# Gate phase reworked to keep the sigmoid, the gated embedding and, in the first layer, the new residual in the PSUM bank, with the semaphores between ScalarE and VectorE redrawn

A Trainium2 kernel in raw Bass, reviewed for correctness before it was run.

## The reference

~~~python
import math
import jax, jax.numpy as jnp
from jax import lax
import numpy as np
D_MODEL = 1024
BATCH = 1
SEQ = 512
DEPTH = 2
CHUNK = 64
N_MIXERS = 2
N_A = (DEPTH + 1) // 2
N_B = DEPTH // 2
N_HEADS_A = 16
HEAD_DIM_A = D_MODEL // N_HEADS_A
Q_BLOCK = 128
D_RNN = D_MODEL
N_BLOCKS_B = 8
BLOCK_B = D_RNN // N_BLOCKS_B
CONV_B = 4
LRU_C = 8.0
D_FF = 2816
CONV_F = 3
D_PLE = 256
LN_EPS = 1e-5
ALPHA = (2.0 * DEPTH) ** 0.25
BETA = (8.0 * DEPTH) ** -0.25
kernel_name = "fox_rglru_deepnorm_convffn_hybrid"
def layer_norm(x, g, b):
    xf = x.astype(jnp.float32)
    mu = jnp.mean(xf, axis=-1, keepdims=True)
    xc = xf - mu
    var = jnp.mean(xc * xc, axis=-1, keepdims=True)
    y = xc * lax.rsqrt(var + LN_EPS) * g.astype(jnp.float32) + b.astype(jnp.float32)
    return y.astype(x.dtype)
def causal_dwconv(x, w, b):
    k, c = w.shape
    y = lax.conv_general_dilated(
        x, w[:, None, :].astype(x.dtype), window_strides=(1,), padding=[(k - 1, 0)],
        dimension_numbers=("NWC", "WIO", "NWC"), feature_group_count=c)
    return y + b.astype(x.dtype)
def forgetting_attention(x, w_in, b_f, w_out):
    bsz, s, _ = x.shape
    h, dh = N_HEADS_A, HEAD_DIM_A
    proj = x @ w_in
    q, k, v, fg = jnp.split(proj, [D_MODEL, 2 * D_MODEL, 3 * D_MODEL], axis=-1)
    q = q.reshape(bsz, s, h, dh).transpose(0, 2, 1, 3)
    k = k.reshape(bsz, s, h, dh).transpose(0, 2, 1, 3)
    v = v.reshape(bsz, s, h, dh).transpose(0, 2, 1, 3)
    log_f = jax.nn.log_sigmoid((fg + b_f).astype(jnp.float32))
    c = jnp.cumsum(log_f, axis=1).transpose(0, 2, 1)
    n_blk = s // Q_BLOCK
    qb = q.reshape(bsz, h, n_blk, Q_BLOCK, dh).transpose(2, 0, 1, 3, 4)
    cb = c.reshape(bsz, h, n_blk, Q_BLOCK).transpose(2, 0, 1, 3)
    pos_k = jnp.arange(s)
    scale = 1.0 / math.sqrt(dh)
    def one_block(args):
        q_i, c_i, i = args
        logits = jnp.einsum("bhqd,bhkd->bhqk", q_i, k).astype(jnp.float32) * scale
        logits = logits + c_i[..., None] - c[:, :, None, :]
        pos_q = i * Q_BLOCK + jnp.arange(Q_BLOCK)
        mask = pos_k[None, :] <= pos_q[:, None]
        logits = jnp.where(mask, logits, -jnp.inf)
        probs = jax.nn.softmax(logits, axis=-1)
        return jnp.einsum("bhqk,bhkd->bhqd", probs.astype(v.dtype), v)
    o = lax.map(one_block, (qb, cb, jnp.arange(n_blk)))
    o = o.transpose(1, 0, 3, 2, 4).reshape(bsz, s, D_MODEL)
    return o @ w_out
def rglru_block(x, w_in, conv_w, conv_b, w_a, b_a, w_i, b_i, lam, w_out):
    bsz, s, _ = x.shape
    proj = x @ w_in
    xb, gb = jnp.split(proj, [D_RNN], axis=-1)
    xb = causal_dwconv(xb, conv_w, conv_b)
    xh = xb.reshape(bsz, s, N_BLOCKS_B, BLOCK_B)
    r = jax.nn.sigmoid(jnp.einsum("bsnc,ncd->bsnd", xh, w_a) + b_a).reshape(bsz, s, D_RNN)
    ig = jax.nn.sigmoid(jnp.einsum("bsnc,ncd->bsnd", xh, w_i) + b_i).reshape(bsz, s, D_RNN)
    log_a = -LRU_C * r.astype(jnp.float32) * jax.nn.softplus(-lam.astype(jnp.float32))
    a = jnp.exp(log_a)
    mult = jnp.sqrt(-jnp.expm1(2.0 * log_a))
    u = mult * (ig * xb).astype(jnp.float32)
    def combine(left, right):
        a1, b1 = left
        a2, b2 = right
        return a1 * a2, a2 * b1 + b2
    _, hseq = lax.associative_scan(combine, (a, u), axis=1)
    y = hseq.astype(x.dtype) * jax.nn.gelu(gb)
    return y @ w_out
def conv_ffn(x, w_up, conv_w, conv_b, w_down):
    hdn = x @ w_up
    hdn = causal_dwconv(hdn, conv_w, conv_b)
    val, gate = jnp.split(hdn, [D_FF], axis=-1)
    return (jax.nn.gelu(gate) * val) @ w_down
def setup_inputs(seed: int = 0) -> dict:
    key = jax.random.key(seed)
    ks = jax.random.split(key, 32)
    f32 = jnp.float32
    nrm = lambda k, shape, sc: jax.random.normal(k, shape, f32) * sc
    x = nrm(ks[0], (BATCH, SEQ, D_MODEL), 1.0)
    p = nrm(ks[1], (DEPTH, BATCH, SEQ, D_PLE), 1.0)
    col_scale = jnp.concatenate([
        jnp.ones((2 * D_MODEL,), f32),
        jnp.full((D_MODEL,), BETA, f32),
        jnp.full((N_HEADS_A,), 0.1, f32)])
    a_w_in = nrm(ks[2], (N_A, D_MODEL, 3 * D_MODEL + N_HEADS_A), D_MODEL ** -0.5) * col_scale
    a_b_f = jnp.linspace(1.0, 6.0, N_HEADS_A, dtype=f32)[None, :] + nrm(ks[3], (N_A, N_HEADS_A), 0.1)
    a_w_out = nrm(ks[4], (N_A, D_MODEL, D_MODEL), D_MODEL ** -0.5 * BETA)
    b_w_in = nrm(ks[5], (N_B, D_MODEL, 2 * D_RNN), D_MODEL ** -0.5)
    b_conv_w = nrm(ks[6], (N_B, CONV_B, D_RNN), CONV_B ** -0.5)
    b_conv_b = nrm(ks[7], (N_B, D_RNN), 0.02)
    b_w_a = nrm(ks[8], (N_B, N_BLOCKS_B, BLOCK_B, BLOCK_B), BLOCK_B ** -0.5)
    b_b_a = nrm(ks[9], (N_B, N_BLOCKS_B, BLOCK_B), 0.02)
    b_w_i = nrm(ks[10], (N_B, N_BLOCKS_B, BLOCK_B, BLOCK_B), BLOCK_B ** -0.5)
    b_b_i = nrm(ks[11], (N_B, N_BLOCKS_B, BLOCK_B), 0.02)
    a_pow_c = jax.random.uniform(ks[12], (N_B, D_RNN), f32, 0.9, 0.999)
    a_base = a_pow_c ** (1.0 / LRU_C)
    b_lam = jnp.log(a_base) - jnp.log1p(-a_base)
    b_w_out = nrm(ks[13], (N_B, D_RNN, D_MODEL), D_RNN ** -0.5 * BETA)
    f_w_up = nrm(ks[14], (DEPTH, D_MODEL, 2 * D_FF), D_MODEL ** -0.5)
    f_conv_w = nrm(ks[15], (DEPTH, CONV_F, 2 * D_FF), CONV_F ** -0.5)
    f_conv_b = nrm(ks[16], (DEPTH, 2 * D_FF), 0.02)
    f_w_down = nrm(ks[17], (DEPTH, D_FF, D_MODEL), D_FF ** -0.5 * BETA)
    ln1_g = 1.0 + nrm(ks[18], (DEPTH, D_MODEL), 0.02)
    ln1_b = nrm(ks[19], (DEPTH, D_MODEL), 0.02)
    ln2_g = 1.0 + nrm(ks[20], (DEPTH, D_MODEL), 0.02)
    ln2_b = nrm(ks[21], (DEPTH, D_MODEL), 0.02)
    ple_w = nrm(ks[22], (DEPTH, D_PLE, D_MODEL), D_PLE ** -0.5 * BETA)
    ple_gate_w = nrm(ks[23], (DEPTH, D_MODEL, D_MODEL), D_MODEL ** -0.5)
    ple_gate_b = nrm(ks[24], (DEPTH, D_MODEL), 0.02)
    return {"x": x, "p": p,
            "a_w_in": a_w_in, "a_b_f": a_b_f, "a_w_out": a_w_out,
            "b_w_in": b_w_in, "b_conv_w": b_conv_w, "b_conv_b": b_conv_b,
            "b_w_a": b_w_a, "b_b_a": b_b_a, "b_w_i": b_w_i, "b_b_i": b_b_i,
            "b_lam": b_lam, "b_w_out": b_w_out,
            "f_w_up": f_w_up, "f_conv_w": f_conv_w, "f_conv_b": f_conv_b, "f_w_down": f_w_down,
            "ln1_g": ln1_g, "ln1_b": ln1_b, "ln2_g": ln2_g, "ln2_b": ln2_b,
            "ple_w": ple_w, "ple_gate_w": ple_gate_w, "ple_gate_b": ple_gate_b}
def reference(x, p, a_w_in, a_b_f, a_w_out,
              b_w_in, b_conv_w, b_conv_b, b_w_a, b_b_a, b_w_i, b_b_i, b_lam, b_w_out,
              f_w_up, f_conv_w, f_conv_b, f_w_down,
              ln1_g, ln1_b, ln2_g, ln2_b,
              ple_w, ple_gate_w, ple_gate_b):
    for i in range(DEPTH):
        j = i // N_MIXERS
        if i % N_MIXERS == 0:
            m = forgetting_attention(x, a_w_in[j], a_b_f[j], a_w_out[j])
        else:
            m = rglru_block(x, b_w_in[j], b_conv_w[j], b_conv_b[j], b_w_a[j], b_b_a[j],
                            b_w_i[j], b_b_i[j], b_lam[j], b_w_out[j])
        x = layer_norm(ALPHA * x + m, ln1_g[i], ln1_b[i])
        ff = conv_ffn(x, f_w_up[i], f_conv_w[i], f_conv_b[i], f_w_down[i])
        x = layer_norm(ALPHA * x + ff, ln2_g[i], ln2_b[i])
        gate = jax.nn.sigmoid(x @ ple_gate_w[i] + ple_gate_b[i])
        x = x + gate * (p[i] @ ple_w[i])
    return x
_drawn_inputs = setup_inputs
def setup_inputs(seed=0):
    import zlib
    import numpy as np
    out = dict(_drawn_inputs(seed))
    spreads = {}
    factors = {'b_conv_b': 2.724, 'b_b_a': 64.0, 'b_b_i': 52.981, 'f_conv_b': 6.27, 'ple_gate_b': 8.0}
    for name, (base, spread) in spreads.items():
        noise = np.random.default_rng([zlib.crc32(name.encode()), seed]).standard_normal(out[name].shape)
        drawn = base * np.exp(spread * noise) if base else spread * noise
        out[name] = __import__('jax').numpy.asarray(drawn.astype(out[name].dtype))
    for name, factor in factors.items():
        out[name] = (out[name] * factor).astype(out[name].dtype)
    return out
~~~

## The kernel before

This version passed the check below.

Parts that the change does not touch are left out, as marked.

~~~python
from contextlib import ExitStack
import concourse.bass as bass
from concourse import mybir
F32 = mybir.dt.float32
F32R = mybir.dt.float32r
BF16 = mybir.dt.bfloat16
ALU = mybir.AluOpType
ACT = mybir.ActivationFunctionType
AX_X = mybir.AxisListType.X
P = 128
SEQ = 512
D_MODEL = 1024
DEPTH = 2
HEADS = 16
HEAD_DIM = D_MODEL // HEADS
D_FF = 2816
D_PLE = 256
CONV_F = 3
CONV_B = 4
LN_EPS = 1e-5
ALPHA = (2.0 * DEPTH) ** 0.25
KT = D_MODEL // P
FT = D_FF // P
PAIRS = HEADS // 2
PLE_TILES = D_PLE // P
QT = SEQ // P
UNIT = KT * P
OUT_TOGETHER = 5
SHIFT_TILES = 3
SLOTS = 4
TURN_AT = 2
FIRST_AT = (1, 1, 4, 5, 6)
SECOND_AT = (0, 1, 3, 4, 5)
GATES_AT = (1, 4)
PARTS_AT = 4
PLE_AT = (1, 3)
EMB_READ = (0, 3, 5, 6, 7, 8, 8, 8, 8, 8)
MASKED = -3.0e38
LOG1P_TERMS = [1.0 / (2 * n + 1) for n in range(9)]
COLS = {}
# ... lines 41 to 51 left out
N_COLS = _columns()
# ... lines 53 to 87 left out
def hybrid_trunk_kernel(nc, xT, pT, w_square, w_down, w_forget, b_forget, w_lru, columns, outT):
    phases = plan()
    with ExitStack() as ctx:
        def sem(name):
            return ctx.enter_context(nc.semaphore(name))
        start = (nc.sbuf_base + 63) // 64 * 64
        size = 207 * 1024
        ctx.enter_context(nc.sbuf_tensor("arena", [P, size // 4], F32))
# ... lines 96 to 128 left out
        tmp_at = at[0]
        tmp = place("tmp", [P, 4, SEQ], F32)
        p_in = place("p_in", [P, PLE_TILES, SEQ], F32, [x_hi_at])
        a = [tmp_at]
# ... lines 133 to 173 left out
        a = [next_at]
        next_hi = place("next_hi", [P, KT, SEQ], F32R, a)
        next_lo = place("next_lo", [P, KT, SEQ], F32R, a)
        banks = [ctx.enter_context(nc.psum_tensor(f"bank{n}", [P, SEQ], F32)) for n in range(8)]
        c_dram = nc.dram_tensor("forget_rows", (HEADS, 2, SEQ), F32, kind="Internal").ap()
        unit_loaded = [sem(f"unit_loaded{s}") for s in range(SLOTS)]
        unit_split = sem("unit_split")
        unit_used = sem("unit_used")
        x_loaded = [sem(f"x_loaded{n}") for n in range(KT // 2)]
        fg_w_loaded, cols_loaded = sem("fg_w_loaded"), sem("cols_loaded")
        consts_set = sem("consts_set")
        x_hi_ready, x_lo_ready = sem("x_hi_ready"), sem("x_lo_ready")
        mix_hi_ready, mix_lo_ready = sem("mix_hi_ready"), sem("mix_lo_ready")
        fg_done, fg_chan, fg_turned, fg_abs, fg_exp, fg_steps, fg_summed, fg_rows = (
            sem(n) for n in ("fg_done", "fg_chan", "fg_turned", "fg_abs", "fg_exp", "fg_steps", "fg_summed",
                             "fg_rows"))
        fg_stored, row_loaded = sem("fg_stored"), sem("row_loaded")
        q_read, q_ready, kv_read, k_ready = sem("q_read"), sem("q_ready"), sem("kv_read"), sem("k_ready")
        vt_done, vt_read = sem("vt_done"), sem("vt_read")
        s_done, max_ready, exp_ready, probs_ready = (sem("s_done"), sem("max_ready"), sem("exp_ready"),
                                                     sem("probs_ready"))
        pt_done, pt_read, pv_done = sem("pt_done"), sem("pt_read"), sem("pv_done")
        o_read = sem("o_read")
        tile_read = {n: sem(f"{n}_read") for n in phases if n not in ("qkv", "rgx", "rgg")}
        part_sum, shift_done, shift_ready, parts_ready, sum_ready, mean_done, var_done, var_ready = (
            sem(n) for n in ("part_sum", "shift_done", "shift_ready", "parts_ready", "sum_ready", "mean_done",
                             "var_done", "var_ready"))
        dev_ready, diag_ready, spread_done, scaled = (
            sem(n) for n in ("dev_ready", "diag_ready", "spread_done", "scaled"))
        dist_ready, square_done = sem("dist_ready"), sem("square_done")
        conv_first, conv_done, gelu_done, h_ready, h_hi_ready, h_lo_ready = (
            sem(n) for n in ("conv_first", "conv_done", "gelu_done", "h_ready", "h_hi_ready", "h_lo_ready"))
        p_loaded, p_hi_ready, p_lo_ready, gated, emb_added = (
            sem(n) for n in ("p_loaded", "p_hi_ready", "p_lo_ready", "gated", "emb_added"))
        lru_w_loaded = sem("lru_w_loaded")
        lam_exp, lam_abs = sem("lam_exp"), sem("lam_abs")
        rg_first, rg_conv, rg_gates, rg_sig, rg_input, rg_sqrt, rg_state, rg_gelu, rg_y = (
            sem(n) for n in ("rg_first", "rg_conv", "rg_gates", "rg_sig", "rg_input", "rg_sqrt", "rg_state",
                             "rg_gelu", "rg_y"))
        emb_done = sem("emb_done")
        stored = sem("stored")
        block = ctx.enter_context(nc.Block())
        def unit_start(widths, r):
            return sum(widths[:r % 3])
        def one(t, m):
            return t[:, m, :] if isinstance(m, int) else t[:, bass.ds(m, 1), :].rearrange("p a n -> p (a n)")
        def next_tiles(r):
            return ((), (0,), (1,), (2, 3))[r]
        @block.sync
        def _(sp):
            for n in range(KT // 4):
                sp.dma_start(x[:, 2 * n:2 * n + 2, :], xT[:, 2 * n:2 * n + 2, :]).then_inc(x_loaded[n], 16)
            square_first = [0]
            for name, ph in phases.items():
                base = square_first[0]
                n = len(ph.slots)
                with sp.Fori(0, ph.iters) as i:
                    for r, s in enumerate(ph.slots):
                        sp.wait_ge(unit_split, ph.slot_free(i, r))
                        w = ph.widths[r]
                        if name.startswith("down"):
                            c = unit_start(ph.widths, r)
                            src = w_down[bass.ds(i * (n // 3) + (int(name[-1]) * KT + r // 3), 1), :, c:c + w]
                        elif name in ("rgx", "rgg"):
                            at_unit = base + (r // 2) * 4 + r % 2 + (2 if name == "rgg" else 0)
                            src = w_square[bass.ds(i * 2 * n + at_unit, 1), :, :]
                        else:
                            src = w_square[bass.ds(i * n + (base + r), 1), :, :]
                        sp.dma_start(stage[:, s, 0:w],
                                     src.rearrange("a p n -> (a p) n")).then_inc(unit_loaded[s], 16)
                if name == "gate0":
                    sp.wait_ge(unit_used, phases["down0"].done(KT // 2 - 1, 5))
                    sp.dma_start(w_ai[:], w_lru.rearrange("m p n -> p m n")).then_inc(lru_w_loaded, 16)
                if name == "rgg":
                    square_first[0] += 2 * ph.iters * n
                elif name != "rgx" and not name.startswith("down"):
                    square_first[0] += ph.iters * n
            for m in range(KT):
                sp.wait_ge(emb_added, 4 + KT + m + 1)
                sp.dma_start(outT[m], x[:, m, :]).then_inc(stored, 16)
            sp.wait_ge(stored, 16 * KT)
        @block.gpsimd
        def _(pool):
            pool.sem_inc(unit_split, SLOTS)
            pool.memset(waiter[:], 0.0)
            pool.memset(shift_of[:], 1.0 / (SHIFT_TILES * P))
            pool.memset(mean_of[:], 1.0 / D_MODEL)
            pool.memset(less_shift[:], -1.0 / P)
            pool.memset(ident[:], 1.0)
            pool.memset(ident_bf[:], 1.0)
            pool.memset(mask_bf[:], 0.0)
            pool.memset(up_to[:], 1.0)
            pool.drain()
            pool.memset(q_a[HEAD_DIM:HEAD_DIM + 2, :, :].bitcast(F32), 1.0)
            pool.drain()
            for m in (ident, ident_bf):
                pool.affine_select(out=m[:], in_=m[:], compare_op=ALU.is_equal, fill=0.0, base=0,
                                   pattern=[[-1, P]], channel_multiplier=1)
            pool.affine_select(out=up_to[:, 0:P], in_=up_to[:, 0:P], compare_op=ALU.is_ge, fill=0.0, base=0,
                               pattern=[[1, P]], channel_multiplier=-1)
            pool.affine_select(out=mask_bf[:], in_=mask_bf[:], compare_op=ALU.is_ge, fill=MASKED, base=0,
                               pattern=[[-1, P]], channel_multiplier=1)
            pool.drain()
            pool.sem_inc(consts_set, 1)
            for ph in phases.values():
                with pool.Fori(0, ph.iters) as i:
                    for r, s in enumerate(ph.slots):
# ... lines 281 to 284 left out
                        pool.drain()
                        pool.tensor_scalar(w_hi[:, s, 0:w], stage[:, s, 0:w], 1.0, 0.0, ALU.mult, ALU.add)
                        pool.drain()
                        pool.tensor_tensor(w_lo[:, s, 0:w], stage[:, s, 0:w], w_hi[:, s, 0:w].bitcast(F32),
                                           ALU.subtract).then_inc(unit_split, 1)
        @block.tensor
        def _(pe):
            pe.sem_inc(unit_used, SLOTS)
            def unit_ready(ph, i, r):
                pe.wait_ge(unit_split, ph.done(i, r))
            def three(out, s, c, m_hi, m_lo, first, last):
                pe.matmul(out, w_hi[:, s, c:c + P], m_hi, start=first, stop=False)
                pe.matmul(out, w_hi[:, s, c:c + P], m_lo, start=False, stop=False)
                return pe.matmul(out, w_lo[:, s, c:c + P], m_hi, start=False, stop=last)
            def whole_tile(ph, i, r, bank, hi, lo, beside={}):
                unit_ready(ph, i, r)
# ... lines 301 to 308 left out
            def token_sums(c, src, weights, start, stop):
                for t in range(QT):
                    mm = pe.matmul(banks[6][:, c + t:c + t + 1], src[:, t * P:(t + 1) * P], weights,
                                   start=start and t == 0, stop=stop, skip_group_check=True)
                return mm
            def norm_parts(n, step):
                if step == 0:
# ... lines 316 to 355 left out
            S_AT = [(3, 384), (4, 0), (3, 0), (2, 0)]
# ... lines 357 to 374 left out
            PT_AT = [(5, 0), (6, 0), (5, 0), (5, 256)]
# ... lines 376 to 403 left out
            def head(j, h, at):
# ... lines 405 to 410 left out
                return {k: (lambda todo=todo: [step() for step in todo]) for k, todo in beside.items()}
            pe.wait_ge(x_lo_ready, KT)
            project(0, 0, 0, {1: turn_forget})
            project(0, 1, 1, {3: sum_forget})
# ... lines 415 to 424 left out
            EARLY_OUT = [(k, r) for r in range(3) for k in range(KT - 1)]
# ... lines 426 to 441 left out
            def square_phase(name, hi, lo, hi_ready, lo_ready, count, together, wide, between=None,
# ... lines 443 to 449 left out
                for k, r, part in steps:
                    if (k, r) in started:
                        continue
                    if k == 0 and part == high:
                        unit_ready(ph, 0, r)
                        pe.wait_ge(tile_read[name], r + 1)
                        if bank_free is not None:
                            bank_free(r)
                    if (k, part) not in waited:
                        waited.add((k, part))
                        pe.wait_ge(hi_ready if part == high else lo_ready, count + k + 1)
                    s, c = ph.slots[r], k * P
                    if part == high:
# ... lines 463 to 470 left out
                with pe.Fori(1, ph.iters) as i:
                    for r in range(4):
                        pe.wait_ge(tile_read[name], i * 4 + (r + 1))
                        whole_tile(ph, i, r, r, hi, lo, beside_last if r == 3 else {})
            def down_tile(name, layer, i, half, beside={}):
                ph = phases[name]
                pe.wait_ge(tile_read[name], i * 2 + (half + 1))
                k = 0
                for part in range(3):
# ... lines 480 to 494 left out
            def ple_tiles(name, layer, a, b):
                ph = phases[name]
                for m in range(a, b):
                    r, c = m // 4, m % 4
                    if c == 0:
                        unit_ready(ph, 0, r)
                    pe.wait_ge(p_lo_ready, (layer + 1) * 2)
                    if m >= 4:
                        pe.wait_ge(tile_read[name], m - 3)
                    for k in range(PLE_TILES):
                        mm = three(banks[2 + m % 4][:], ph.slots[r], (c * 2 + k) * P, p_hi[:, k, :], p_lo[:, k, :],
# ... lines 506 to 510 left out
                if b == KT:
                    pe.wait_ge(tile_read[name], KT - 2)
            def rest_of_layer(layer):
                square_phase(f"out{layer}", mix_hi, mix_lo, mix_hi_ready, mix_lo_ready, layer * KT,
# ... lines 515 to 519 left out
                square_phase(f"up{layer}", x_hi, x_lo, x_hi_ready, x_lo_ready, (layer * 3 + 1) * KT, KT, 3)
                pe.wait_ge(tile_read[f"up{layer}"], 4 + 2 * FT - 2)
                down_rounds(f"down{layer}", layer, 0, KT // 4)
                norm_shift(2 * layer + 1)
# ... lines 524 to 546 left out
            def rg_tile(name, m, bank, beside={}):
                whole_tile(phases[name], m // 4, m % 4, bank, next_hi, next_lo, beside)
            pe.wait_ge(tile_read["gate0"], 4 + KT)
            pe.wait_ge(x_lo_ready, 3 * KT + 1)
            rg_tile("rgx", 0, 0, {k: (lambda k=k: pe.wait_ge(x_lo_ready, 3 * KT + k + 2)) for k in range(KT - 1)})
            rg_tile("rgx", 1, 1)
            pe.wait_ge(lru_w_loaded, 16)
# ... lines 554 to 562 left out
            for m in range(2, KT):
                if m < 6:
                    pe.wait_ge(rg_sig, KT - 1 if m < 4 else KT)
                    pe.wait_ge(rg_input, KT - 1 if m < 4 else KT)
                else:
                    pe.wait_ge(rg_state, m + 1)
# ... lines 569 to 571 left out
        def _(dve):
# ... lines 573 to 588 left out
            def norm_tile(n, m):
                xm = x[:, m, :]
                dve.tensor_tensor(dist[:, m % 2, :], xm, shift[:], ALU.subtract).then_inc(dist_ready, 1)
            def layer_norm(n, layer, g):
                def center(m):
# ... lines 594 to 602 left out
                dve.tensor_tensor(norm_stat[:, QT:2 * QT], banks[6][:, QT:2 * QT], norm_stat[:, 0:QT],
                                  ALU.subtract).then_inc(var_ready, 1)
                dve.wait_ge(dev_ready, n + 1)
                dve.reciprocal(norm_stat[:, 0:QT], norm_stat[:, QT:2 * QT])
# ... lines 607 to 614 left out
                for m in range(KT + 1):
# ... lines 616 to 619 left out
                    if m > 0:
                        dve.wait_ge(x_hi_ready, (x_round[0] * KT) + m)
                        dve.tensor_tensor(x_lo[:, m - 1, :], x[:, m - 1, :], x_hi[:, m - 1, :].bitcast(F32),
                                          ALU.subtract).then_inc(x_lo_ready, 1)
                    if m + 4 < KT:
                        center(m + 4)
# ... lines 626 to 628 left out
            def residual_phase(name, n, per_round, units):
                ph = phases[name]
                def residual(i, r, add_from, add_to):
# ... lines 632 to 634 left out
                    dve.scalar_tensor_tensor(xm, xm, ALPHA, banks[r][:], ALU.mult,
                                             ALU.add).then_inc(tile_read[name], 1)
                    dve.drain()
                    if add_from is not None:
# ... lines 639 to 665 left out
            for m in range(KT):
                dve.wait_ge(x_hi_ready, m + 1)
                dve.tensor_tensor(x_lo[:, m, :], x[:, m, :], x_hi[:, m, :].bitcast(F32),
                                  ALU.subtract).then_inc(x_lo_ready, 1)
            x_round[0] = 1
            dve.wait_ge(fg_done, 1)
            dve.tensor_scalar(z_chan[:], banks[5][0:HEADS, :], bf[:, 0:1], None, ALU.add).then_inc(fg_chan, 1)
            z, e, r0, r1, acc, minus_log = (fg[:, n, :] for n in range(6))
            dve.wait_ge(fg_turned, 1)
# ... lines 675 to 680 left out
            dve.drain()
            dve.scalar_tensor_tensor(minus_log, acc, 2.0, z, ALU.mult, ALU.add).then_inc(fg_steps, 1)
            lz, le, l0, l1, l2 = (lam4[:, n, :] for n in range(5))
            c = COLS["rg_lam"]
# ... lines 685 to 718 left out
            def normalise(j, h):
# ... lines 720 to 726 left out
                dve.drain()
                dve.sem_inc(probs_ready, 1)
            def mixed(j):
                dve.wait_ge(mix_hi_ready, j + 1)
                lo = mix_lo[:, bass.ds(j, 1), :].rearrange("p a n -> p (a n)")
                hi = mix_hi[:, bass.ds(j, 1), :].rearrange("p a n -> p (a n)")
                dve.tensor_tensor(lo, banks[7][:], hi.bitcast(F32), ALU.subtract)
                dve.drain()
                dve.sem_inc(mix_lo_ready, 1)
                dve.sem_inc(o_read, 1)
            dve.sem_inc(o_read, 1)
            queries(0, False)
            dve.wait_ge(fg_summed, 1)
            dve.tensor_copy(c_rows[:, 0, :], banks[7][0:HEADS, :])
            dve.drain()
            dve.tensor_tensor(c_rows[:, 1, :], banks[7][0:HEADS, :], c_rows[:, 0, :].bitcast(F32),
                              ALU.subtract).then_inc(fg_rows, 1)
            keys_low(0)
            dve.wait_ge(lam_exp, 1)
            log1p_twice(l0, le, l1, l1, l2)
            dve.tensor_scalar(lz, lz, 0.0, 4.0, ALU.max, ALU.mult)
            dve.drain()
            dve.scalar_tensor_tensor(lam4[:, 5, :], l2, 8.0, lz, ALU.mult, ALU.add)
            dve.drain()
            dve.tensor_scalar(lz, lam4[:, 5, :], -2.0, None, ALU.mult).then_inc(lam_abs, 1)
# ... lines 752 to 765 left out
            def conv_ffn(layer):
                name = f"up{layer}"
                base = COLS["conv", layer]
                with dve.Fori(0, FT // 2) as i:
                    for half in range(2):
                        for part in (1, 0):
                            r = half * 2 + part
                            c = (i * 4 + r) * (CONV_F + 1) + base
                            t = tmp[:, r, :]
                            dve.wait_ge(conv_first, layer * 2 * FT + i * 4 + (half * 2 + (2 - part)))
                            dve.scalar_tensor_tensor(t[:, 1:SEQ], banks[r][:, 0:SEQ - 1], cols[:, bass.ds(c + 1, 1)],
                                                     t[:, 1:SEQ], ALU.mult, ALU.add)
                            dve.drain()
                            dve.scalar_tensor_tensor(t[:, 2:SEQ], banks[r][:, 0:SEQ - 2], cols[:, bass.ds(c, 1)],
                                                     t[:, 2:SEQ], ALU.mult, ALU.add).then_inc(conv_done, 1)
                            dve.wait_ge(conv_done, layer * 2 * FT + i * 4 + (half * 2 + (2 - part)))
                        dve.sem_inc(tile_read[name], 2)
                        n = layer * FT + i * 2 + (half + 1)
                        dve.wait_ge(gelu_done, n)
                        dve.tensor_tensor(tmp[:, half * 2, :], tmp[:, half * 2, :], tmp[:, half * 2 + 1, :],
                                          ALU.mult).then_inc(h_ready, 1)
                        dve.wait_ge(h_hi_ready, n)
                        lo = h_lo[:, bass.ds(i * 2 + half, 1), :].rearrange("p a n -> p (a n)")
                        hi = h_hi[:, bass.ds(i * 2 + half, 1), :].rearrange("p a n -> p (a n)")
                        dve.tensor_tensor(lo, tmp[:, half * 2, :], hi.bitcast(F32), ALU.subtract)\
                            .then_inc(h_lo_ready, 1)
            def embed(layer):
                for k in range(PLE_TILES):
                    dve.wait_ge(p_hi_ready, layer * 2 + k + 1)
                    dve.tensor_tensor(p_lo[:, k, :], p_in[:, k, :], p_hi[:, k, :].bitcast(F32),
                                      ALU.subtract).then_inc(p_lo_ready, 1)
            def gate(layer):
                last = layer == DEPTH - 1
                with dve.Fori(0, 2) as i:
                    for r in range(4):
                        m = i * 4 + r
                        xm = x[:, bass.ds(m, 1), :].rearrange("p a n -> p (a n)")
                        dve.wait_ge(gated, i * 4 + (layer * KT + r + 1))
                        dve.tensor_tensor(tmp[:, r, :], tmp[:, r, :],
                                          emb[:, bass.ds(m, 1), :].rearrange("p a n -> p (a n)"), ALU.mult)
                        dve.drain()
                        dve.tensor_tensor(xm, xm, tmp[:, r, :], ALU.add).then_inc(emb_added, 1)
                        dve.drain()
                        if not last:
                            for m in next_tiles(r):
                                dve.wait_ge(x_hi_ready, i * 4 + (x_round[0] * KT + m + 1))
                                dve.tensor_tensor(one(next_lo, i * 4 + m), one(x, i * 4 + m),
                                                  one(next_hi, i * 4 + m).bitcast(F32),
                                                  ALU.subtract).then_inc(x_lo_ready, 1)
                x_round[0] += not last
            def rest_of_layer(layer):
                residual_phase(f"out{layer}", 2 * layer, 4, 1)
                dve.sem_inc(tile_read[f"up{layer}"], 4)
                layer_norm(2 * layer, layer, "ln1_g")
                dve.sem_inc(tile_read[f"down{layer}"], 2)
                conv_ffn(layer)
                embed(layer)
                residual_phase(f"down{layer}", 2 * layer + 1, 2, 3)
                layer_norm(2 * layer + 1, layer, "ln2_g")
                gate(layer)
            dve.sem_inc(h_lo_ready, 2)
            dve.sem_inc(emb_added, 4)
            for layer in range(DEPTH):
                dve.sem_inc(tile_read[f"out{layer}"], 4)
            rest_of_layer(0)
            def rg_convolve(m):
                c = m * (CONV_B + 1) + COLS["rg_conv"]
                dve.wait_ge(rg_first, m + 1)
                for lag in range(1, CONV_B):
                    dve.scalar_tensor_tensor(conv_x[:, m % 4, lag:SEQ], banks[m % 2][:, 0:SEQ - lag],
                                             cols[:, c + CONV_B - 1 - lag:c + CONV_B - lag],
                                             conv_x[:, m % 4, lag:SEQ], ALU.mult, ALU.add)
                    dve.drain()
                dve.sem_inc(rg_conv, 1)
            def rg_gated_input(m):
                dve.wait_ge(rg_sig, m + 1)
                dve.tensor_tensor(drive[:, m % 2, :], banks[3 + 2 * (m % 2)][:], conv_x[:, m % 4, :],
                                  ALU.mult).then_inc(rg_input, 1)
            def rg_scan(m):
                dve.wait_ge(rg_sqrt, m + 1)
                half_t = banks[6 + m % 2][:]
                dve.scalar_tensor_tensor(half_t, decay[:, m % 2, :], 1.0, half_t, ALU.add, ALU.mult)
                dve.drain()
                dve.tensor_tensor(half_t, half_t, drive[:, m % 2, :], ALU.mult)
                dve.drain()
                dve.tensor_tensor_scan(state[:, m, :], decay[:, m % 2, :], half_t, 0.0, ALU.mult,
                                       ALU.add).then_inc(rg_state, 1)
            def rg_output(m):
                dve.wait_ge(rg_gelu, m + 1)
                dve.wait_ge(rg_state, m + 1)
                dve.tensor_tensor(banks[m][:], state[:, m, :], banks[m][:], ALU.mult).then_inc(rg_y, 1)
            def rg_low(m):
                dve.wait_ge(mix_hi_ready, m + 1 + KT)
                dve.tensor_tensor(mix_lo[:, m, :], banks[m][:], mix_hi[:, m, :].bitcast(F32),
                                  ALU.subtract).then_inc(mix_lo_ready, 1)
            for m in range(4):
                rg_convolve(m)
# ... lines 863 to 889 left out
        def _(act):
            def norm_squares(n):
                act.wait_ge(shift_done, n + 1)
                act.copy(shift[:], banks[6][:]).then_inc(shift_ready, 1)
                for m in range(KT):
                    act.wait_ge(dist_ready, n * KT + m + 1)
                    act.activation(dist[:, m % 2, :], dist[:, m % 2, :], ACT.Square).then_inc(square_done, 1)
            def layer_norm(n, layer, b, beside=None):
                act.wait_ge(var_ready, n + 1)
                act.activation(norm_stat[:, QT:2 * QT], norm_stat[:, QT:2 * QT], ACT.Sqrt,
                               bias=LN_EPS).then_inc(dev_ready, 1)
                if beside is not None:
                    beside(-1)
                for m in range(KT):
# ... lines 904 to 906 left out
                    act.activation(x[:, m, :], x[:, m, :], ACT.Identity,
                                   bias=cols[:, c:c + 1]).then_inc(x_hi_ready, 1)
                    if beside is not None:
                        beside(m)
            act.dma_start(wf[:], w_forget).then_inc(fg_w_loaded, 16)
# ... lines 912 to 915 left out
            for m in range(KT):
                if m % 2 == 0:
                    act.wait_ge(x_loaded[m // 2], 16)
                act.copy(x_hi[:, m, :], x[:, m, :]).then_inc(x_hi_ready, 1)
            act.wait_ge(fg_abs, 1)
            act.activation(fg[:, 1, :], fg[:, 1, :], ACT.Exp, scale=-1.0).then_inc(fg_exp, 1)
# ... lines 922 to 939 left out
            def values(j, turned):
                act.wait_ge(unit_used, phases["qkv"].done(j, 2))
                if turned:
                    act.wait_ge(vt_done, j)
                act.copy(v_chan[:], banks[0][:]).then_inc(kv_read, 1)
            def token_values(j):
                act.wait_ge(vt_done, j + 1)
                act.copy(v_tok[:].rearrange("p t c -> p (t c)"), banks[7][:]).then_inc(vt_read, 1)
            def exponentials(j, h, weighed):
                if weighed:
                    act.wait_ge(pt_done, j * 6 - (3 - h * 3))
                for n, (t, (bank, c)) in enumerate(((3, (2, 0)), (2, (3, 0)), (0, (3, 384)), (1, (4, 0)))):
                    act.wait_ge(max_ready, j * 8 + (h * 4 + max(n + 1, 3 if n in (1, 2) else 0)))
                    a0, w = t * (t + 1) // 2 * P, (t + 1) * P
                    act.activation(probs[:, h, a0:a0 + w], banks[bank][:, c:c + w], ACT.Exp,
                                   bias=stat[:, h, t:t + 1], accum_out=stat[:, h, 4 + t:5 + t])
                    act.drain()
                    act.sem_inc(exp_ready, 1)
            def turned_probs(j, h, weighed):
                for step, (bank, a0, w) in enumerate(((5, 0, 512), (6, 512, 384), (5, 896, 384))):
                    act.wait_ge(pt_done, j * 6 + (h * 3 + step + 1))
                    if step == 0 and weighed:
                        act.wait_ge(pv_done, j * 2 + h)
                    act.copy(probs_t[:, a0:a0 + w], banks[bank][:, 0:w]).then_inc(pt_read, 1)
            def outputs(j):
                act.wait_ge(pv_done, j * 2 + 2)
                act.copy(mix_hi[:, bass.ds(j, 1), :].rearrange("p a n -> p (a n)"), banks[7][:])\
                    .then_inc(mix_hi_ready, 1)
            def attend(j, j_next, project_it, first):
                exponentials(j, 0, not first)
                token_values(j)
                exponentials(j, 1, not first)
                turned_probs(j, 0, not first)
                if project_it:
                    keys(j_next, True)
                turned_probs(j, 1, True)
                outputs(j)
                if project_it:
                    values(j_next, True)
            act.sem_inc(pt_read, 1)
            act.sem_inc(exp_ready, 1)
            keys(0, False)
            values(0, False)
# ... lines 983 to 986 left out
            def conv_ffn(layer):
                name = f"up{layer}"
                base = COLS["conv", layer]
                with act.Fori(0, FT // 2) as i:
                    for half in range(2):
                        act.wait_ge(unit_used, phases[name].done(i, half * 2 + 1))
                        act.wait_ge(h_lo_ready, i * 2 + (layer * FT + half + 1))
                        for part in (1, 0):
                            r = half * 2 + part
                            c = (i * 4 + r) * (CONV_F + 1) + base
                            act.activation(tmp[:, r, :], banks[r][:], ACT.Identity, bias=cols[:, bass.ds(c + 3, 1)],
                                           scale=cols[:, bass.ds(c + 2, 1)]).then_inc(conv_first, 1)
                        act.wait_ge(conv_done, i * 4 + (layer * 2 * FT + half * 2 + 1))
                        act.activation(tmp[:, half * 2 + 1, :], tmp[:, half * 2 + 1, :],
                                       ACT.Gelu_apprx_tanh).then_inc(gelu_done, 1)
                        act.wait_ge(h_ready, i * 2 + (layer * FT + half + 1))
                        act.copy(h_hi[:, bass.ds(i * 2 + half, 1), :].rearrange("p a n -> p (a n)"),
                                 tmp[:, half * 2, :]).then_inc(h_hi_ready, 1)
            def embedding_input(layer):
                act.wait_ge(unit_used, phases[f"up{layer}"].done(2 * FT // 4 - 1, 3))
                act.wait_ge(h_lo_ready, layer * FT + 2 + FT)
                act.dma_start(p_in[:], pT[layer]).then_inc(p_loaded, 16)
                act.wait_ge(p_loaded, 16 * (layer + 1))
                for k in range(PLE_TILES):
                    act.copy(p_hi[:, k, :], p_in[:, k, :]).then_inc(p_hi_ready, 1)
            def embedding(layer, a, b):
                for m in range(a, b):
                    act.wait_ge(emb_done, layer * KT + m + 1)
                    act.copy(emb[:, m, :], banks[2 + m % 4][:]).then_inc(tile_read[f"ple{layer}"], 1)
            def gate(layer):
                name = f"gate{layer}"
                with act.Fori(0, 2) as i:
                    for r in range(4):
                        act.wait_ge(unit_used, phases[name].done(i, r))
                        act.wait_ge(emb_added, i * 4 + (layer * KT + r + 1))
                        act.activation(tmp[:, r, :], banks[r][:], ACT.Sigmoid,
                                       bias=cols[:, bass.ds(i * 4 + (COLS["gate_b", layer] + r), 1)])\
                            .then_inc(gated, 1)
                        act.drain()
                        act.sem_inc(tile_read[name], 1)
                        if layer < DEPTH - 1:
                            for m in next_tiles(r):
                                act.wait_ge(emb_added, i * 4 + (4 + layer * KT + m + 1))
                                act.copy(one(next_hi, i * 4 + m), one(x, i * 4 + m)).then_inc(x_hi_ready, 1)
            def rest_of_layer(layer):
                norm_squares(2 * layer)
                layer_norm(2 * layer, layer, "ln1_b")
                conv_ffn(layer)
                embedding_input(layer)
                norm_squares(2 * layer + 1)
                act.sem_inc(tile_read[f"gate{layer}"], 4)
                layer_norm(2 * layer + 1, layer, "ln2_b",
                           lambda m: embedding(layer, EMB_READ[m + 1], EMB_READ[m + 2]))
                gate(layer)
            rest_of_layer(0)
            act.wait_ge(lam_abs, 2)
            def rg_conv_first(m):
                c = m * (CONV_B + 1) + COLS["rg_conv"]
                act.wait_ge(unit_used, phases["rgx"].done(m // 4, m % 4))
                if m >= 4:
                    act.wait_ge(rg_input, m - 3)
                act.activation(conv_x[:, m % 4, :], banks[m % 2][:], ACT.Identity,
                               bias=cols[:, c + CONV_B:c + CONV_B + 1],
                               scale=cols[:, c + CONV_B - 1:c + CONV_B]).then_inc(rg_first, 1)
            def rg_sigmoids(m):
                c = COLS["rg_ba"] + m
                d = COLS["rg_bi"] + m
                act.wait_ge(rg_gates, m + 1)
                act.activation(gate_r[:, m % 2, :], banks[2 + 2 * (m % 2)][:], ACT.Sigmoid, bias=cols[:, c:c + 1])
                act.activation(banks[3 + 2 * (m % 2)][:], banks[3 + 2 * (m % 2)][:], ACT.Sigmoid,
                               bias=cols[:, d:d + 1])
                act.drain()
                act.sem_inc(rg_sig, 1)
            def rg_decays(m):
                if m >= 2:
# ... lines 1062 to 1072 left out
            def rg_high(m):
                act.wait_ge(rg_y, m + 1)
                act.copy(mix_hi[:, m, :], banks[m][:]).then_inc(mix_hi_ready, 1)
            for m in range(4):
                rg_conv_first(m)
# ... lines 1078 to 1091 left out
def _tiles(w):
    k, n = w.shape[0] // P, w.shape[1] // P
    return w.reshape(k, P, n, P).transpose(2, 1, 0, 3).reshape(n, P, k * P)
def _per_channel(v):
    return v.reshape(-1, P).T
def kernel(**inputs):
    import numpy as np
# ... lines 1099 to 1104 left out
    def rest(layer):
# ... lines 1106 to 1108 left out
        out += [np.concatenate([ple[4 * n + c] for c in range(4)], axis=1) for n in range(2)]
        return out + list(_tiles(g["ple_gate_w"][layer]))
    square += rest(0)
    rg = _tiles(g["b_w_in"][0])
# ... lines 1113 to 1137 left out
    ins = [nc.dram_tensor(n, a.shape, F32, kind="ExternalInput").ap() for n, a in arrays.items()]
    out = nc.dram_tensor("outT", (KT, P, SEQ), F32, kind="ExternalOutput").ap()
# ... lines 1140 to 1143 left out
~~~

## The change

The change takes the `tmp` buffer out of the per-layer gate. ScalarE applies the sigmoid in place in `banks[r]`. VectorE then multiplies by `emb` in the same bank and adds `x`, in the first layer into the same bank, in the last layer into `x`. In the first layer ScalarE copies the finished tile from the bank into `next_hi` and back into `x`, and VectorE forms `next_lo` from the bank. Each tile is split for the next matmul as soon as it is ready, so the `next_tiles` schedule goes away, along with the initial credit of 4 on `emb_added`; VectorE now hands the bank back to TensorE.

~~~diff
--- before.py
+++ after.py
@@ -202,10 +202,10 @@
             sem(n) for n in ("dev_ready", "diag_ready", "spread_done", "scaled"))
         dist_ready, square_done = sem("dist_ready"), sem("square_done")
         conv_first, conv_done, gelu_done, h_ready, h_hi_ready, h_lo_ready = (
             sem(n) for n in ("conv_first", "conv_done", "gelu_done", "h_ready", "h_hi_ready", "h_lo_ready"))
-        p_loaded, p_hi_ready, p_lo_ready, gated, emb_added = (
-            sem(n) for n in ("p_loaded", "p_hi_ready", "p_lo_ready", "gated", "emb_added"))
+        p_loaded, p_hi_ready, p_lo_ready, gated, emb_added, x_kept = (
+            sem(n) for n in ("p_loaded", "p_hi_ready", "p_lo_ready", "gated", "emb_added", "x_kept"))
         lru_w_loaded = sem("lru_w_loaded")
         lam_exp, lam_abs = sem("lam_exp"), sem("lam_abs")
         rg_first, rg_conv, rg_gates, rg_sig, rg_input, rg_sqrt, rg_state, rg_gelu, rg_y = (
             sem(n) for n in ("rg_first", "rg_conv", "rg_gates", "rg_sig", "rg_input", "rg_sqrt", "rg_state",
@@ -216,10 +216,8 @@
         def unit_start(widths, r):
             return sum(widths[:r % 3])
         def one(t, m):
             return t[:, m, :] if isinstance(m, int) else t[:, bass.ds(m, 1), :].rearrange("p a n -> p (a n)")
-        def next_tiles(r):
-            return ((), (0,), (1,), (2, 3))[r]
         @block.sync
         def _(sp):
             for n in range(KT // 4):
                 sp.dma_start(x[:, 2 * n:2 * n + 2, :], xT[:, 2 * n:2 * n + 2, :]).then_inc(x_loaded[n], 16)
@@ -248,9 +246,9 @@
                     square_first[0] += 2 * ph.iters * n
                 elif name != "rgx" and not name.startswith("down"):
                     square_first[0] += ph.iters * n
             for m in range(KT):
-                sp.wait_ge(emb_added, 4 + KT + m + 1)
+                sp.wait_ge(emb_added, KT + m + 1)
                 sp.dma_start(outT[m], x[:, m, :]).then_inc(stored, 16)
             sp.wait_ge(stored, 16 * KT)
         @block.gpsimd
         def _(pool):
@@ -794,25 +792,27 @@
                     dve.wait_ge(p_hi_ready, layer * 2 + k + 1)
                     dve.tensor_tensor(p_lo[:, k, :], p_in[:, k, :], p_hi[:, k, :].bitcast(F32),
                                       ALU.subtract).then_inc(p_lo_ready, 1)
             def gate(layer):
+                name = f"gate{layer}"
                 last = layer == DEPTH - 1
                 with dve.Fori(0, 2) as i:
                     for r in range(4):
                         m = i * 4 + r
                         xm = x[:, bass.ds(m, 1), :].rearrange("p a n -> p (a n)")
+                        gate_bank = banks[r][:]
                         dve.wait_ge(gated, i * 4 + (layer * KT + r + 1))
-                        dve.tensor_tensor(tmp[:, r, :], tmp[:, r, :],
+                        dve.tensor_tensor(gate_bank, gate_bank,
                                           emb[:, bass.ds(m, 1), :].rearrange("p a n -> p (a n)"), ALU.mult)
                         dve.drain()
-                        dve.tensor_tensor(xm, xm, tmp[:, r, :], ALU.add).then_inc(emb_added, 1)
+                        dve.tensor_tensor(xm if last else gate_bank, gate_bank, xm, ALU.add).then_inc(emb_added, 1)
+                        if not last:
+                            dve.wait_ge(x_hi_ready, i * 4 + (x_round[0] * KT + r + 1))
+                            dve.tensor_tensor(one(next_lo, m), gate_bank, one(next_hi, m).bitcast(F32),
+                                              ALU.subtract).then_inc(x_lo_ready, 1)
+                            dve.wait_ge(x_kept, i * 4 + (r + 1))
                         dve.drain()
-                        if not last:
-                            for m in next_tiles(r):
-                                dve.wait_ge(x_hi_ready, i * 4 + (x_round[0] * KT + m + 1))
-                                dve.tensor_tensor(one(next_lo, i * 4 + m), one(x, i * 4 + m),
-                                                  one(next_hi, i * 4 + m).bitcast(F32),
-                                                  ALU.subtract).then_inc(x_lo_ready, 1)
+                        dve.sem_inc(tile_read[name], 1)
                 x_round[0] += not last
             def rest_of_layer(layer):
                 residual_phase(f"out{layer}", 2 * layer, 4, 1)
                 dve.sem_inc(tile_read[f"up{layer}"], 4)
@@ -823,9 +823,8 @@
                 residual_phase(f"down{layer}", 2 * layer + 1, 2, 3)
                 layer_norm(2 * layer + 1, layer, "ln2_g")
                 gate(layer)
             dve.sem_inc(h_lo_ready, 2)
-            dve.sem_inc(emb_added, 4)
             for layer in range(DEPTH):
                 dve.sem_inc(tile_read[f"out{layer}"], 4)
             rest_of_layer(0)
             def rg_convolve(m):
@@ -1017,18 +1016,15 @@
                 name = f"gate{layer}"
                 with act.Fori(0, 2) as i:
                     for r in range(4):
                         act.wait_ge(unit_used, phases[name].done(i, r))
-                        act.wait_ge(emb_added, i * 4 + (layer * KT + r + 1))
-                        act.activation(tmp[:, r, :], banks[r][:], ACT.Sigmoid,
+                        act.activation(banks[r][:], banks[r][:], ACT.Sigmoid,
                                        bias=cols[:, bass.ds(i * 4 + (COLS["gate_b", layer] + r), 1)])\
                             .then_inc(gated, 1)
-                        act.drain()
-                        act.sem_inc(tile_read[name], 1)
                         if layer < DEPTH - 1:
-                            for m in next_tiles(r):
-                                act.wait_ge(emb_added, i * 4 + (4 + layer * KT + m + 1))
-                                act.copy(one(next_hi, i * 4 + m), one(x, i * 4 + m)).then_inc(x_hi_ready, 1)
+                            act.wait_ge(emb_added, i * 4 + (layer * KT + r + 1))
+                            act.copy(one(next_hi, i * 4 + r), banks[r][:]).then_inc(x_hi_ready, 1)
+                            act.copy(one(x, i * 4 + r), banks[r][:]).then_inc(x_kept, 1)
             def rest_of_layer(layer):
                 norm_squares(2 * layer)
                 layer_norm(2 * layer, layer, "ln1_b")
                 conv_ffn(layer)
~~~

## The check

The check is the build for the chip, then a run in the instruction-level simulator with its race detector on. The run must end, and the outputs must be finite and agree with the reference within bounds. The ways it can end:

A. it passes
B. a data race: two accesses to the same memory (SBUF, PSUM or DRAM) that nothing orders, a PSUM bank conflict among them
C. a semaphore race: a wait that different increments can meet, or an increment or clear that is not ordered with a wait and can change what the wait sees
D. deadlock or hang: instructions wait on each other for ever, whether the build finds the cycle, the simulator stops, or the run times out
E. NaN or inf turns up in an output or on the way
F. wrong values: finite, but they differ from the reference by more than the check allows
G. a read of memory that was never written or still holds another tile's data, or an access out of bounds
H. the build refuses the kernel: no space, an operand or instruction that the hardware rules do not allow, or a check of the builder such as low-precision accumulation
I. the chip stops the program with an error

## The review, before the run

**Bank hand-off, step by step (layer 0, tile m = 4i + r).**
- PE finishes bank r, and ACT waits `unit_used`. ACT writes the sigmoid in place and increments `gated`.
- DVE waits `gated`, multiplies in place, drains, adds `xm` into the bank and increments `emb_added`.
- ACT waits `emb_added` ≥ 4i + r + 1. It then issues two reads of the bank: `act.copy(one(next_hi, i * 4 + r), banks[r][:]).then_inc(x_hi_ready, 1)` and `act.copy(one(x, i * 4 + r), banks[r][:]).then_inc(x_kept, 1)`.
- DVE waits only `x_hi_ready`, then runs `dve.tensor_tensor(one(next_lo, m), gate_bank, ...)`. It waits `x_kept` after that instruction.

**Least trusted place.** The DVE subtract starts once the first copy has completed, the second ACT copy is issued right behind the first, and both read all 128 partitions of `banks[r]`. Nothing orders them: `x_kept` is waited on after the subtract is issued.

By the Trainium skill's "PSUM — Partial Sum Buffer" page, a ScalarE read and a VectorE read of one bank and quadrant at the same time is a collision, although neither writes. Each instruction covers 512 columns and takes roughly half a microsecond or more, so they overlap on all eight tiles of layer 0. The values would be the same in a plain memory model; the fault is the bank conflict.

The old code avoided this, since both engines read `x` in SBUF. Elsewhere the kernel hands a bank over whole. `rg_high` makes one copy before `rg_low` reads, and `outputs` does the same before `mixed`. In `exponentials`, `max(n + 1, 3 if n in (1, 2) else 0)` delays ACT on bank 3 until the max of the other tile in that bank is done. That suggests sharing a bank between ACT and DVE is treated as forbidden even at disjoint columns.

**Counts.**
- `x_hi_ready`: 24 before the gate (x_round = 3, KT = 8), and the wait is 24 + 4i + r + 1. One increment per tile. Correct.
- `x_lo_ready`: still eight in tile order, so PE's `3 * KT + 1` and later waits hold.
- `emb_added`: the credit of 4 is gone. ACT waits 4i + r + 1 in layer 0, and SP waits `KT + m + 1`, which is tile m of layer 1. Consistent in the code shown.
- `x_kept`: used in layer 0 only, 1 to 8. Correct.
- `tile_read["gate*"]`: 4 from ACT, then 8 from DVE. The first DVE increment needs `gated`, which needs PE's matmuls, which needed ACT's 4. The mixed increments are therefore ordered. PE's waits of 5 to 8, and of 12 before `rgx`, are met.

**Reuse.**
- PE rewrites bank r only after the DVE increment that follows `x_kept` and a drain, so both readers are finished.
- ACT's write to `x` follows DVE's read of `xm` through `emb_added`. DVE waits `x_kept` before layer 1 touches `x`.
- `next_hi[m]` is still written only after tile m's `emb_added`, as before, so no new aliasing hazard appears.
- Layer 1's removed ACT wait protected only `tmp`. The bank is now protected by `tile_read`.

**Deadlock.** ACT waits for DVE's add, and DVE waits for ACT's copies, in the same tile order. PE has four banks of credit. No cycle.

**Operand rules.** Each DVE instruction has one PSUM and one SBUF input, and its PSUM writes are fp32. ACT reads and writes fp32 in PSUM. Legal.

**Numerics and uninitialised reads.** The arithmetic is the same as before, and `next_lo` is taken from the same fp32 value as `next_hi`. `emb` is complete before the sigmoid in ACT's order. Nothing new is read unwritten.

The remaining doubt is whether the detector counts two reads of one bank.

Chances: A 0.25, B 0.65, C 0.03, D 0.02, E 0.01, F 0.01, G 0.01, H 0.01, I 0.01.

Forecast: B.

## The result

The version failed with a data race.

~~~text
PsumBankConflict: PSUM bank conflict (core 0): DVE READ(bank0) and the earlier Activation READ(bank0) both use PSUM bank 0, partitions 0-31, and nothing orders them: the earlier instruction is Activation instruction #346 and engine DVE is only synchronized with Activation instructions through #345. Two engines may not access one 2048-byte PSUM bank within the same 32-partition quadrant at the same time, reads included and whether or not their bytes overlap (here partitions 0-127 on Activation and 0-127 on DVE): the bank is one single-ported RAM per partition and the hardware does not arbitrate. On trn2 the NEFF runs to completion and NRT reports TRAINIUM_NC_ERROR_TYPE_PSUM_COLLISION (NRT_EXEC_COMPLETED_WITH_ERR, code 1004), a colliding read can return corrupted data and a colliding Activation or DVE write is mostly dropped; measured for every pairing of a PE write, an Activation read or write and a DVE read or write in one block, clean across quadrants and across banks. Order the two with a semaphore wait, or put them on different banks. (neuron-cc's scheduler fences such pairs, in a pass concourse does not run; Tile serializes the accesses to each PSUM bank.)
Prior Instruction I-6786 : ACT TensorCopy out=[dt.float32@x_49_set:R[Activation_tmp_6787][[4096, 128], [1, 512]]] in=[dt.float32@bank0_set:[[512, 128], [1, 512]]]  update:S[x_kept]++1
Current Instruction I-5547 : DVE TensorTensor out=[dt.float32r@next_lo_100_set:R[DVE_tmp_5550][[4096, 128], [1, 512]]] in=[dt.float32@bank0_set:[[512, 128], [1, 512]], dt.float32@next_hi_99_set:R[DVE_tmp_5548][[4096, 128], [1, 512]]] op=AluOpType.subtract  update:S[x_lo_ready]++1
~~~

## The repair

A later version passed the same check. Against the failing version:

~~~diff
--- before.py
+++ after.py
@@ -197,20 +197,20 @@
         tile_read = {n: sem(f"{n}_read") for n in phases if n not in ("qkv", "rgx", "rgg")}
         part_sum, shift_done, shift_ready, parts_ready, sum_ready, mean_done, var_done, var_ready = (
             sem(n) for n in ("part_sum", "shift_done", "shift_ready", "parts_ready", "sum_ready", "mean_done",
                              "var_done", "var_ready"))
         dev_ready, diag_ready, spread_done, scaled = (
             sem(n) for n in ("dev_ready", "diag_ready", "spread_done", "scaled"))
         dist_ready, square_done = sem("dist_ready"), sem("square_done")
         conv_first, conv_done, gelu_done, h_ready, h_hi_ready, h_lo_ready = (
             sem(n) for n in ("conv_first", "conv_done", "gelu_done", "h_ready", "h_hi_ready", "h_lo_ready"))
-        p_loaded, p_hi_ready, p_lo_ready, gated, emb_added, x_kept = (
-            sem(n) for n in ("p_loaded", "p_hi_ready", "p_lo_ready", "gated", "emb_added", "x_kept"))
+        p_loaded, p_hi_ready, p_lo_ready, gated, emb_added = (
+            sem(n) for n in ("p_loaded", "p_hi_ready", "p_lo_ready", "gated", "emb_added"))
         lru_w_loaded = sem("lru_w_loaded")
         lam_exp, lam_abs = sem("lam_exp"), sem("lam_abs")
         rg_first, rg_conv, rg_gates, rg_sig, rg_input, rg_sqrt, rg_state, rg_gelu, rg_y = (
             sem(n) for n in ("rg_first", "rg_conv", "rg_gates", "rg_sig", "rg_input", "rg_sqrt", "rg_state",
                              "rg_gelu", "rg_y"))
         emb_done = sem("emb_done")
         stored = sem("stored")
         block = ctx.enter_context(nc.Block())
         def unit_start(widths, r):
@@ -803,21 +803,21 @@
                         dve.wait_ge(gated, i * 4 + (layer * KT + r + 1))
                         dve.tensor_tensor(gate_bank, gate_bank,
                                           emb[:, bass.ds(m, 1), :].rearrange("p a n -> p (a n)"), ALU.mult)
                         dve.drain()
                         dve.tensor_tensor(xm if last else gate_bank, gate_bank, xm, ALU.add).then_inc(emb_added, 1)
                         if not last:
                             dve.wait_ge(x_hi_ready, i * 4 + (x_round[0] * KT + r + 1))
                             dve.tensor_tensor(one(next_lo, m), gate_bank, one(next_hi, m).bitcast(F32),
                                               ALU.subtract).then_inc(x_lo_ready, 1)
-                            dve.wait_ge(x_kept, i * 4 + (r + 1))
                         dve.drain()
-                        dve.sem_inc(tile_read[name], 1)
+                        if last:
+                            dve.sem_inc(tile_read[name], 1)
                 x_round[0] += not last
             def rest_of_layer(layer):
                 residual_phase(f"out{layer}", 2 * layer, 4, 1)
                 dve.sem_inc(tile_read[f"up{layer}"], 4)
                 layer_norm(2 * layer, layer, "ln1_g")
                 dve.sem_inc(tile_read[f"down{layer}"], 2)
                 conv_ffn(layer)
                 embed(layer)
                 residual_phase(f"down{layer}", 2 * layer + 1, 2, 3)
@@ -1017,19 +1017,20 @@
                 with act.Fori(0, 2) as i:
                     for r in range(4):
                         act.wait_ge(unit_used, phases[name].done(i, r))
                         act.activation(banks[r][:], banks[r][:], ACT.Sigmoid,
                                        bias=cols[:, bass.ds(i * 4 + (COLS["gate_b", layer] + r), 1)])\
                             .then_inc(gated, 1)
                         if layer < DEPTH - 1:
                             act.wait_ge(emb_added, i * 4 + (layer * KT + r + 1))
                             act.copy(one(next_hi, i * 4 + r), banks[r][:]).then_inc(x_hi_ready, 1)
-                            act.copy(one(x, i * 4 + r), banks[r][:]).then_inc(x_kept, 1)
+                            act.wait_ge(x_lo_ready, i * 4 + (3 * KT + r + 1))
+                            act.copy(one(x, i * 4 + r), banks[r][:]).then_inc(tile_read[name], 1)
             def rest_of_layer(layer):
                 norm_squares(2 * layer)
                 layer_norm(2 * layer, layer, "ln1_b")
                 conv_ffn(layer)
                 embedding_input(layer)
                 norm_squares(2 * layer + 1)
                 act.sem_inc(tile_read[f"gate{layer}"], 4)
                 layer_norm(2 * layer + 1, layer, "ln2_b",
                            lambda m: embedding(layer, EMB_READ[m + 1], EMB_READ[m + 2]))
~~~

## Which parts matter

Each of these was run through the same check:

- only the part of the repair at lines 812 to 814 (from `dve.wait_ge(x_kept, i * 4 + (r + 1))`) of the failing version: failed with a data race, as before
- only the part of the repair at lines 1026 to 1026 (from `act.copy(one(x, i * 4 + r), banks[r][:]).then_inc(x_kept, 1)`) of the failing version: deadlocked ("DeadlockException: Deadlock detected! / simulate(): machine quiescent with 6 timeline(s) still parked — deadlock: /   core 0 I-1033: parked on SemWait { wait: SyncWait { sync_type: semaphore, id: 105, ant_name: Some("unit_used"), wait_mode: sem_ge_reg, wait_value: None, wait_reg: Some("Pool_tmp_1030") }, receive_overhead_ns: 35 }")
- the repair without its part at lines 206 to 207 (from `p_loaded, p_hi_ready, p_lo_ready, gated, emb_added, x_kept = (`) of the failing version: passed the check

## Why

**The fault.** In the layer 0 gate, `banks[r]` is both the working buffer and the source for three readers. ScalarE issues two copies from it back to back:

`act.copy(one(next_hi, i * 4 + r), banks[r][:]).then_inc(x_hi_ready, 1)`
`act.copy(one(x, i * 4 + r), banks[r][:]).then_inc(x_kept, 1)`

VectorE waits only for the first copy, `dve.wait_ge(x_hi_ready, i * 4 + (x_round[0] * KT + r + 1))`, and then subtracts from `gate_bank` into `next_lo`. The line `dve.wait_ge(x_kept, i * 4 + (r + 1))` stands after the subtract. It therefore orders the second copy against the later `tile_read` increment, not against the subtract.

So once the first copy completes, the copy into `x` and the subtract both read the whole bank with nothing between them. The tool reports this pair. The prior instruction is the ScalarE copy with `update:S[x_kept]++1`; the current one is the VectorE subtract with `update:S[x_lo_ready]++1`. VectorE is synchronized "through #345" while the copy is #346, which fits a wait that covers only the copy before it. Bank 0 means r = 0; the message does not give the trip. The same code order holds for every r in layer 0. Layer 1 skips both copies and the subtract.

Neither access writes the bank. The rule broken is about one bank and quadrant, not about bytes.

**The repair.** The line that orders the pair is `act.wait_ge(x_lo_ready, i * 4 + (3 * KT + r + 1))`, before the second copy. With KT = 8, `x_lo_ready` stands at 24 when the gate starts: eight from the first split and eight from each of two layer norms. Tile 4i + r therefore waits for its own subtract, the value 25 + 4i + r. The three reads become a chain: first copy, subtract, second copy.

The last reader is now ScalarE, so its second copy increments `tile_read[name]`. VectorE drops its `x_kept` wait and increments `tile_read` only in the last layer. This is a real ordering, so it cures the conflict.

**What the part runs decide.**
- The VectorE part alone still raced. The second ScalarE copy still had no wait for the subtract before it.
- The ScalarE part alone deadlocked. In code order VectorE performs the subtract, then waits `x_kept`, then would increment `tile_read`. ScalarE waits `x_lo_ready`, then copies into `x`, now incrementing `tile_read`. Nothing increments `x_kept` any more, so by the code VectorE stops at its first tile. The rest follows: ScalarE stops at the next `emb_added`, TensorE runs out of bank credit and Pool waits for units. The message prints only the Pool wait on `unit_used`.
- So of the parts run, the ScalarE part brings the ordering and needs the VectorE part to go with it.
- Removing the declaration of `x_kept` has nothing to do with it. The repair without that part passed.

**Not settled.** Moving the `x_kept` wait in front of the subtract in the failing version would also order the two reads by the code; not run. The run stopped at the first conflict, so it says nothing of the other tiles or of how long the two reads would overlap.

## On a chip

Yes, it could do harm: the Trainium skill's page "PSUM — Partial Sum Buffer" reports that a ScalarE read against a VectorE read of one bank and quadrant raised `PSUM_COLLISION` (status 1004) on every execute measured, with colliding readers mostly getting wrong data. Here that could corrupt `x` or `next_lo`. Those measurements forced the streams to overlap; that these two instructions overlap on a chip rests on the code order alone and was not run.

## The review in hindsight

The review was right, on the pair that the tool named. The deciding step was to list the two ScalarE copies beside the VectorE subtract and note where the wait stood: "`x_kept` is waited on after the subtract is issued." It then did not stop at the fact that both accesses are reads, and applied the PSUM rule by bank and quadrant. It also drew on `exponentials`, where the code already holds ScalarE back until the VectorE maximum of the other tile in bank 3 is done.

One step is stronger than its support: "so they overlap on all eight tiles of layer 0". The code shows that nothing orders the pair on any of the eight tiles. The run names one pair in bank 0, and actual overlap in time was not shown. The closing doubt, "whether the detector counts two reads of one bank", is answered by the message, which says "reads included".

## What to carry to other kernels

When a change makes a PSUM bank the shared source of several readers, list every TensorE, ScalarE and VectorE access to that bank, reads included, and find the wait between each pair on different engines. Two unordered reads from ScalarE and VectorE that were harmless in SBUF are a bank conflict when they share a PSUM bank and quadrant. Check that a wait stands before the access it is meant to order; a wait after it protects only what follows. When the last reader of a bank changes engine, move the increment that frees the bank together with the waits whose increments it replaces: here the ScalarE half alone deadlocked, and the VectorE half alone, which adds no ordering between the two reads, still raced.
